# A change to a kernel

A Trainium2 kernel in Tile. Each change is traced through the code before it is run; then its result is given, and at the end why.

## The inputs

From the reference program:

~~~python
D_MODEL = 1024
BATCH = 1
SEQ = 2048
DEPTH = 1
HEAD_DIM = 64
MIX_WIDTH = D_MODEL
N_MIXERS = 4
HEADS_PER_MIXER = MIX_WIDTH // (N_MIXERS * HEAD_DIM)
GROUP_WIDTH = HEADS_PER_MIXER * HEAD_DIM
N_HEADS_TOTAL = N_MIXERS * HEADS_PER_MIXER
QUERY_BLOCK = 128
NUM_BUCKETS = 32
REL_MAX_DIST = 2048
DILATED_CONFIGS = ((128, 1), (512, 4), (2048, 16))
SWA_WINDOW = 128
SWA_KV_HEADS = HEADS_PER_MIXER // 2
DIFF_QK_DIM = HEAD_DIM // 2
CMP_LEN = 32
CMP_STRIDE = 16
CMP_HIDDEN = 256
SLC_BLOCK = 64
SLC_TOPK = 16
NSA_WINDOW = 512
NSA_BRANCHES = 3
RMS_EPS = 1e-6
NEG_INF = -1e30
FORCE_SELECT = 1e9
TINY = 1e-30
PROJ_SIZES = (
    GROUP_WIDTH, GROUP_WIDTH, GROUP_WIDTH,
    GROUP_WIDTH, SWA_KV_HEADS * HEAD_DIM, SWA_KV_HEADS * HEAD_DIM,
    GROUP_WIDTH, GROUP_WIDTH, GROUP_WIDTH,
    GROUP_WIDTH, HEAD_DIM, HEAD_DIM, HEAD_DIM, HEAD_DIM, HEAD_DIM, HEAD_DIM,
    HEADS_PER_MIXER * NSA_BRANCHES,
    MIX_WIDTH,
)
PROJ_WIDTH = sum(PROJ_SIZES)
def setup_inputs(seed: int = 0) -> dict:
    key = jax.random.key(seed)
    ks = jax.random.split(key, 15)
    nrm = lambda k, shape, sc: sc * jax.random.normal(k, shape, jnp.float32)
    return {
        'x': nrm(ks[0], (BATCH, SEQ, D_MODEL), 1.0),
        'rel_bias_table': nrm(ks[1], (NUM_BUCKETS, N_HEADS_TOTAL), 0.5),
        'norm_w': 1.0 + nrm(ks[2], (DEPTH, D_MODEL), 0.02),
        'w_in': nrm(ks[3], (DEPTH, D_MODEL, PROJ_WIDTH), D_MODEL ** -0.5),
        'w_out': nrm(ks[4], (DEPTH, MIX_WIDTH, D_MODEL), MIX_WIDTH ** -0.5),
        'qk_gain': 1.0 + nrm(ks[5], (DEPTH, 8, HEAD_DIM), 0.02),
        'qk_gain_diff': 1.0 + nrm(ks[6], (DEPTH, 2, DIFF_QK_DIM), 0.02),
        'attn_sinks': nrm(ks[7], (DEPTH, HEADS_PER_MIXER), 1.0),
        'diff_lambda': nrm(ks[8], (DEPTH, 4, DIFF_QK_DIM), 0.1),
        'diff_subln': 1.0 + nrm(ks[9], (DEPTH, HEAD_DIM), 0.02),
        'cmp_pos': nrm(ks[10], (DEPTH, 2, CMP_LEN, HEAD_DIM), 0.02),
        'cmp_w1': nrm(ks[11], (DEPTH, 2, CMP_LEN * HEAD_DIM, CMP_HIDDEN), (CMP_LEN * HEAD_DIM) ** -0.5),
        'cmp_b1': nrm(ks[12], (DEPTH, 2, CMP_HIDDEN), 0.02),
        'cmp_w2': nrm(ks[13], (DEPTH, 2, CMP_HIDDEN, HEAD_DIM), CMP_HIDDEN ** -0.5),
        'cmp_b2': nrm(ks[14], (DEPTH, 2, HEAD_DIM), 0.02),
    }
def setup_inputs(seed=0):
    import zlib
    import numpy as np
    out = dict(_drawn_inputs(seed))
    spreads = {}
    factors = {'norm_w': 5.385,
     'qk_gain': 8.0,
     'qk_gain_diff': 8.0,
     'attn_sinks': 8.0,
     'diff_lambda': 4.771,
     'diff_subln': 8.0,
     'cmp_pos': 8.0,
     'cmp_b1': 8.0,
     'cmp_b2': 8.0}
    for name, (base, spread) in spreads.items():
        noise = np.random.default_rng([zlib.crc32(name.encode()), seed]).standard_normal(out[name].shape)
        drawn = base * np.exp(spread * noise) if base else spread * noise
        out[name] = __import__('jax').numpy.asarray(drawn.astype(out[name].dtype))
    for name, factor in factors.items():
        out[name] = (out[name] * factor).astype(out[name].dtype)
    return out
~~~

## The kernel

This version passes the check below. Parts that the changes do not touch are left out, as marked.

~~~python
import math
from contextlib import ExitStack
import numpy as np
import concourse.bass as bass
import concourse.tile as tile
from concourse import mybir
from concourse._compat import with_exitstack
from concourse.masks import make_identity
F32 = mybir.dt.float32
F32R = mybir.dt.float32r
BF16 = mybir.dt.bfloat16
AF = mybir.ActivationFunctionType
# ... lines 13 to 15 left out
D = 1024
NT = S // 128
KT = D // 128
# ... lines 19 to 24 left out
QKV = {
    "C": list(range(1280, 2048)),
    "D": (list(range(2048, 2304)) + list(range(2432, 2496)) + list(range(2560, 2624)) + list(range(2304, 2432))
# ... lines 28 to 31 left out
GATE = {"C": (0, 164), "D": (164, 444), "A": (444, 608), "B": (608, 1024)}
COLS = {g: QKV[g] + [2700 + i for i in range(*GATE[g])] for g in QKV}
NORM = {"C": (16, 32), "D": (6, 64), "A": (8, 64), "B": (6, 64)}
VAT = {"C": (512, 4), "D": (512, 2), "A": (512, 4), "B": (384, 2)}
# ... lines 36 to 38 left out
for _n, _l in (("full", 2175), ("win", 767), ("b", 383), ("a1", 383), ("a4", 383), ("a16", 255), ("cmp", 16 * 159)):
# ... lines 40 to 47 left out
def _onehot():
    d = np.arange(2175) - 127
    parts = [(d, d >= 0)]
    d = np.arange(767) - 127
    parts.append((d, (d >= 0) & (d <= 511)))
    d = np.arange(383) - 127
    parts.append((d, (d >= 0) & (d <= 127)))
    parts.append((d, (d >= 0) & (d <= 128)))
    parts.append((d * 4, (d >= 0) & (d <= 128)))
    d = np.arange(255) - 127
    parts.append((d * 16, (d >= 0) & (d <= 128)))
    d = (np.arange(16)[:, None] + 16 * (np.arange(159)[None, :] - 31) - 31).reshape(-1)
    parts.append((d, d >= 0))
    oh = np.zeros((97, LB), np.float32)
    at = 0
    for dist, ok in parts:
# ... lines 64 to 87 left out
def tile_hybrid_heads(ctx, tc, a):
    nc = tc.nc
    PE, V, A, G = nc.tensor, nc.vector, nc.scalar, nc.gpsimd
    sy = nc.sync
    ctx.enter_context(tc.manual_schedule())
    const = ctx.enter_context(tc.tile_pool(name="const", bufs=1))
    dram = ctx.enter_context(tc.tile_pool(name="dram", bufs=1, space=bass.MemoryType.DRAM))
    ps_j = ctx.enter_context(tc.tile_pool(name="ps_j", bufs=2, space=bass.MemoryType.PSUM))
    ps_s = ctx.enter_context(tc.tile_pool(name="ps_s", bufs=2, space=bass.MemoryType.PSUM))
    ps_t = ctx.enter_context(tc.tile_pool(name="ps_t", bufs=3, space=bass.MemoryType.PSUM))
    ps_o = ctx.enter_context(tc.tile_pool(name="ps_o", bufs=1, space=bass.MemoryType.PSUM))
    T = dict(PE=0.0, ACT=0.0, DVE=0.0, POOL=0.0, SP=0.0, DMA=0.0)
    ring = {"s": [0.0] * 2, "pt": [0.0] * 3, "j": [0.0] * 2, "o": [0.0]}
    nxt = dict.fromkeys(ring, 0)
    waiting = []
    urgent = []
    fillers = []
    INF = 1e18
    def op(eng, ns, after=0.0):
        T[eng] = max(T[eng], after) + ns
        return T[eng] + 120.0
# ... lines 109 to 112 left out
    def vv(n):
        return 1.042 * n + 68.0
    def mv(dst, src, after=0.0):
        sy.dma_start(dst, src)
        T["SP"] = max(T["SP"], T["PE"], after) + 475.0
        T["DMA"] = max(T["DMA"], T["SP"] + 650.0) + 4.0 * math.prod(dst.shape) / 360.0
        return T["DMA"] + 1900.0
    class Later:
        def __init__(self, ready, f):
            self.ready, self.f = ready, f
        def run(self):
            if self.f is not None:
                f, self.f = self.f, None
                f()
    def defer(ready, f):
        h = Later(ready, f)
        waiting.append(h)
        return h
    def urg():
        return max(urgent[0][0], at("pt"), free("th", 2) if urgent[0][2] else 0.0)
    def soon():
        return min([h.ready for h in waiting if h.f is not None] + [urg() for u in urgent[:1]] + [INF])
    def poll():
        again = True
        while again:
            again = False
            if urgent and urg() <= T["PE"] + 60.0:
                T["PE"] = max(T["PE"], urg())
                urgent.pop(0)[1]()
                again = True
            for h in list(waiting):
                if h.f is None:
                    waiting.remove(h)
                elif h.ready <= T["PE"]:
# ... lines 147 to 151 left out
    def take(tag):
        while at(tag) == INF:
# ... lines 154 to 156 left out
        ring[tag][k] = INF
        return tag, k
    def give(slot, t):
        ring[slot[0]][slot[1]] = t
    def force():
        h = min((h for h in waiting if h.f is not None), key=lambda h: h.ready, default=None)
        if urgent and (h is None or urgent[0][0] < h.ready and urg() < INF):
            urgent.pop(0)[1]()
# ... lines 165 to 170 left out
    def alloc(tag, bufs):
        r = released.setdefault(tag, [])
        while free(tag, bufs) == INF:
            force()
        t = free(tag, bufs)
        r.append(INF)
        return tag, len(r) - 1, t
    def release(h, t):
        released[h[0]][h[1]] = t
    count = {}
    def stored_one(*key):
        count[key] = count.get(key, 0) + 1
    def have(g, p):
        return count.get(("T", g, p), 0) == SPLITS[g] and count.get(("V", g, p), 0) == 4
# ... lines 185 to 209 stand in the diff
            need = fill_need()
            if need <= T["PE"]:
                fill_step()
            else:
                T["PE"] = max(T["PE"], min(need, soon()))
            poll()
    def drain():
        poll()
        while waiting or urgent:
            until = soon()
            while T["PE"] < until and fill_need() <= T["PE"]:
                fill_step()
            T["PE"] = max(T["PE"], min(until, fill_need()))
            poll()
    def drive(units, nbuf=3, depth=2):
# ... lines 225 to 234 left out
        while len(us) < len(units) or steps or tq or pq or cq:
            poll()
            while not steps and len(us) < len(units) and (
                    len(us) < depth or tdone[len(us) - depth] == len(us[len(us) - depth]["banks"])):
                new_unit()
            now = T["PE"] + 60.0
# ... lines 241 to 243 left out
            if pq and (not cq or pq[0][1] < len(us[pq[0][0]]["banks"]) - 1):
                k, bi = pq[0]
                r = max(us[k]["pready"].get(bi, INF), us[k].get("values", float)())
                cand.append((max(r, at("o")) if bi == 0 else r, 1))
            if tq and len(pq) < nbuf:
                k, bi = tq[0]
                r = us[k]["ready"](bi)
                if r is not None:
# ... lines 252 to 254 left out
            fn = fill_need()
            if fn < INF:
# ... lines 257 to 260 left out
            else:
                c = min(cand) if cand else (INF, 9)
                if soon() < c[0]:
                    T["PE"] = max(T["PE"], soon())
                    continue
            T["PE"] = max(T["PE"], c[0])
            if c[1] == 0:
                k, r, ot = cq.pop(0)
                us[k]["close"](ot)
            elif c[1] == 1:
                k, bi = pq.pop(0)
                u = us[k]
                prods(u, bi)
                if bi == len(u["banks"]) - 1:
# ... lines 275 to 277 left out
                    e = op("ACT", av(u["n"] * 128), T["PE"] + 120.0)
                    give(u["slot"], e)
                    cq.append((k, e, ot))
            elif c[1] == 2:
                k, bi = tq.pop(0)
# ... lines 283 to 285 left out
            elif c[1] == 3:
                steps.pop(0)[1]()
            else:
                fill_step()
    def turn_bank(u, bi):
        tr, rows, _ = u["banks"][bi]
        slot = take("pt")
# ... lines 293 to 302 left out
        def low():
            V.tensor_tensor(pl[:rows, :n], ps[:rows, :n], ph[:rows, :n], op=OP.subtract)
            e2 = op("DVE", vv(n), e)
            give(slot, e2)
            u["pready"][bi] = e2
        defer(e, low)
    def prods(u, bi):
        ph, pl = u["split"].pop(bi)
# ... lines 311 to 326 left out
    def o_turn(ot, n, dst, wt=None):
        slot = take("pt")
# ... lines 329 to 336 left out
        e = op("DVE", vv(n * 64), e)
        give(slot, e)
        if wt is not None:
# ... lines 340 to 358 left out
    GROUPS = {"C": [0, 0, 4, 4], "A": [1, 1, 5, 5], "B": [2, 2, 6], "D": [3, 3, 7, None]}
    fvec = dram.tile([16, LB], F32, name="fvec")
    TT = {(g, j): dram.tile([256, S], F32, name="t%s%d" % (g, j))
          for g in "CDAB" for j in range(len(GROUPS[g])) if GROUPS[g][j] is not None}
    TC = [dram.tile([128, 16, 128], F32, name="tc%d" % i) for i in range(2)]
    VV = {g: dram.tile([S, VAT[g][1] * 128], F32, name="vv" + g) for g in "CDAB"}
    dg_d = dram.tile([S, 12], F32, name="dg_d")
    gate_d = dram.tile([S, D], F32, name="gate_d")
    y_d = {g: dram.tile([S, 256], F32, name="y" + g) for g in "ABCD"}
    yp_d = dram.tile([S, 256], F32, name="yp_d")
    acc_d = dram.tile([S, D], F32, name="acc_d")
# ... lines 370 to 372 left out
    def raw(t):
# ... lines 374 to 376 left out
        return mv(dst, bass.AP(tensor=v.tensor, offset=v.offset, ap=[[1, 128], [1, width]]))
    def small_constants():
# ... lines 379 to 382 left out
        dl = px.tile([128, 512], F32, name="sq", bufs=1)
# ... lines 384 to 394 left out
    def bias_vectors(bp):
# ... lines 396 to 408 left out
        yield mv(oh, a["onehot"])
        for c0 in range(0, LB, 512):
            n = min(512, LB - c0)
            fs = bp.tile([16, 512], F32, name="fs", bufs=4)
            yield lambda: at("s")
# ... lines 414 to 418 left out
            e = op("DVE", vv(n), e)
            give(slot, e)
            mv(fvec[:, c0:c0 + n], fs[:, :n])
    wb = const.tile([128, 16 * WMAX], F32R, name="wb")
    px = ctx.enter_context(tc.tile_pool(name="px", bufs=2))
    progress = {}
    def project(g, first=None):
# ... lines 426 to 436 left out
        def x_load(t, c):
            xt = px.tile([128, 512], F32, name="xt")
            X[t, c] = (xt, mv(xt, a["xt"][t][:, c * 512:(c + 1) * 512], xt_ready.get((t - 1, c), 0.0)))
        def x_split(t, c):
            xt, e = X[t, c]
            h = px.tile([128, 512], F32R, name="xh", bufs=3)
            l = px.tile([128, 512], F32R, name="xl", bufs=3)
            G.tensor_scalar(h, xt, 1.0, 0.0, op0=OP.mult, op1=OP.add)
            e = op("POOL", 600.0, e)
            G.tensor_tensor(l, xt, h, op=OP.subtract)
# ... lines 447 to 449 left out
        def w_load(i, after=0.0):
            hf, k = divmod(i, KT)
            lo, hi = CH[hf]
            if first:
                rw = first.tile([128, 512], F32, name="raw0", bufs=16)
            else:
                rw = px.tile([128, 512], F32, name="raw", bufs=4)
            raws[i] = (rw, mv(rw[:, :hi - lo], a["w_" + g][k][:, lo:hi], after))
            wready[hf, k] = INF
            defer(raws[i][1], lambda: w_split(i))
        depth = 16 if first else 4
        def w_split(i):
            hf, k = divmod(i, KT)
            lo, hi = CH[hf]
            rw, e = raws[i]
# ... lines 465 to 467 left out
            A.activation(h[:, lo:hi], rw[:, :hi - lo], AF.Copy, scale=nw[:, k:k + 1])
            e = op("ACT", av(hi - lo, 1), e)
            def low():
                V.scalar_tensor_tensor(l[:, lo:hi], rw[:, :hi - lo], nw[:, k:k + 1], h[:, lo:hi],
                                       op0=OP.mult, op1=OP.subtract)
                wready[hf, k] = op("DVE", vv(hi - lo), e)
                if i + depth < 2 * KT:
                    w_load(i + depth, wready[hf, k])
            defer(e, low)
        def row_scale(t):
            xr = first.tile([128, D], F32, name="xr", bufs=2)
            r = mv(xr, a["x"][t * 128:(t + 1) * 128, :])
            def go():
                sq = first.tile([128, D], F32, name="sqx", bufs=1)
                ss = px.tile([128, 2], F32, name="ssx")
                A.activation(sq, xr, AF.Square, accum_out=ss[:, 0:1])
                e = op("ACT", av(D, 1), r)
                G.tensor_scalar(ss[:, 0:1], ss[:, 0:1], 1.0 / D, EPS, op0=OP.mult, op1=OP.add)
                G.tensor_tensor(rr[:, t:t + 1], ss[:, 0:1], expo[:, 0:1], op=OP.pow)
# ... lines 487 to 490 left out
            return defer(r, go)
        def evac_qk(t, ps, e, st, keep):
# ... lines 493 to 495 left out
            hs = alloc("sq", 1)
            sq = px.tile([128, 512], F32, name="sq", bufs=1)
            A.activation(sq[:, :nn], st[:, :nn], AF.Square)
            e = op("ACT", av(nn), e)
            if g == "D":
                A.activation(st[:, nn:512], st[:, nn:512], AF.Copy, scale=rr[:, t:t + 1])
                op("ACT", av(128, 1))
            ss = px.tile([128, 16], F32, name="ss")
            def two():
                V.tensor_reduce(ss[:, :nh], sq[:, :nn].rearrange("p (h d) -> p h d", d=dh), AX.X, OP.add)
                e2 = op("DVE", vv(nn), e)
                release(hs, e2)
                G.tensor_scalar(ss[:, :nh], ss[:, :nh], r2[:, 0 if dh == 32 else 1, t:t + 1], EPS,
                                op0=OP.mult, op1=OP.add)
                G.tensor_tensor(ss[:, :nh], ss[:, :nh], expo[:, :nh], op=OP.pow)
                G.tensor_scalar(ss[:, :nh], ss[:, :nh], rr[:, t:t + 1], 0.0, op0=OP.mult, op1=OP.add)
                e3 = op("POOL", 700.0 + 174.0 * nh, e2)
                def three():
                    G.tensor_tensor(st[:, :nn].rearrange("p (h d) -> p h d", d=dh),
                                    st[:, :nn].rearrange("p (h d) -> p h d", d=dh),
                                    ss[:, :nh].unsqueeze(2).broadcast_to([128, nh, dh]), op=OP.mult)
# ... lines 517 to 520 left out
                chain.append(defer(e3, three))
            chain.append(defer(e, two))
        chain = []
        def run_chain():
            while chain:
                chain.pop(0).run()
        def values(t, ps, lo, e, then):
# ... lines 528 to 530 left out
            hd = alloc("vst", 2)
            vs = px.tile([128, 4, 128], F32R, name="vst")
            A.activation(vs[:, :nv, 0:64], vp, AF.Copy, scale=r1)
            e = op("ACT", av(nv * 64, 1), max(e, hd[2]))
            def low():
                V.scalar_tensor_tensor(vs[:, :nv, 64:128], vp, r1, vs[:, :nv, 0:64], op0=OP.mult, op1=OP.subtract)
                e2 = op("DVE", vv(nv * 64), e)
                then(e2)
                def go():
                    release(hd, mv(VV[g][rows, :], raw(vs)[:, :nv].rearrange("p h d -> p (h d)")))
                    stored_one("V", g, t // 4)
                defer(e2, go)
            defer(e, low)
        def gates(t, ps, e):
            rows = slice(t * 128, (t + 1) * 128)
            e0 = max(ve, 512)
            hd = alloc("gst", 2)
            gt = px.tile([128, 420], F32, name="gst")
            A.activation(gt[:, :w - e0], ps[:, e0 - 512:w - 512], AF.Copy, scale=rr[:, t:t + 1])
            e = op("ACT", av(w - e0, 1), max(e, hd[2]))
            ng = g1 - g0
            def go():
                if g == "D":
                    mv(dg_d[rows, :], gt[:, 0:12])
                release(hd, mv(gate_d[rows, g0:g1], gt[:, w - e0 - ng:w - e0]))
                stored_one("gates")
            defer(e, go)
            return e
        def turn(t3, j, gi, keep):
# ... lines 560 to 565 left out
            if j == len(GROUPS[g]) - 1:
                for _, hk in keep:
                    release(hk, e)
            def split(src, dst, gc, e):
                hd = alloc("th", 2)
                th = px.tile([128, 512], F32R, name="th")
                tl = px.tile([128, 512], F32R, name="tl")
                A.activation(th, src, AF.Copy, scale=gc)
                e = op("ACT", av(512, 1), max(e, hd[2]))
                def low():
                    V.scalar_tensor_tensor(tl, src, gc, th, op0=OP.mult, op1=OP.subtract)
                    e2 = op("DVE", vv(512), e)
                    def go():
                        mv(dst[0:128, s4], raw(th))
                        release(hd, mv(dst[128:256, s4], raw(tl)))
                        stored_one("T", g, t3 // 4)
                    defer(e2, go)
                    give(slot, e2)
                defer(e, low)
            if gi is not None:
# ... lines 586 to 604 stand in the diff
        for i in range(depth):
            w_load(i)
        if first:
            scales = {t: row_scale(t) for t in range(2)}
        for c in range(2):
            x_split(0, c)
        keep = []
        for t in range(NT):
            yield 0.0
            progress[g] = t
            if first and t == 8:
                for h in scales.values():
                    h.run()
            hk = alloc("stqk", 5)
            st = px.tile([128, 512], F32, name="stqk", bufs=5)
            keep.append((st, hk))
            for ci, (lo, hi) in enumerate(CH):
                n = hi - lo
                ps = None
                for k in range(KT):
                    if (t, k // 4) not in xt_ready:
                        x_split(t, k // 4)
                    yield lambda: max(at("j") if ps is None else 0.0, xt_ready[t, k // 4], wready.get((ci, k), INF))
                    if ps is None:
# ... lines 629 to 651 left out
                if ci == 0:
                    evac_qk(t, ps, e, st, keep)
                    if va < 512:
                        values(t, ps, 0, T["ACT"], lambda e, slot=slot: give(slot, e))
                    else:
                        give(slot, T["ACT"] + 120.0)
                else:
                    e = gates(t, ps, e)
                    if va >= 512:
                        values(t, ps, 512, e, lambda e, slot=slot: give(slot, e))
                    else:
                        give(slot, e)
            if t % 4 == 3:
                keep = []
            if first and t == 2:
                for need in bias_vectors(first):
                    yield need
    def load_k(th, tl, g, j, r0):
        for i, t_ in enumerate((th, tl)):
            for half in range(2):
                e = mv(raw(t_)[half * 64:half * 64 + 64], TT[g, j][i * 128 + r0:i * 128 + r0 + 64, :])
        return e
    def load_q(tq, src, r0, c0, n):
        for i in range(2):
            e = mv(raw(tq)[i * 64:i * 64 + 64], src[i * 128 + r0:i * 128 + r0 + 64, c0:c0 + n])
        return e
    def load_v(dst, g, col):
        return mv(raw(dst), dv(VV[g])[:, :, col * 128:(col + 1) * 128])
    def row_steps(pool, tag, bufs, q, kst, H, t, need, done, mask=None, free=None):
# ... lines 681 to 683 left out
        def chunk(ci, k0):
            if ci == 0:
                st["row"] = pool.tile([128, S], F32, name=tag, bufs=bufs)
                if free:
                    free[0] = INF
# ... lines 689 to 692 left out
            np_ = len(kst) + (mask is not None)
            for i, k in enumerate(kst):
                PE.matmul(ps[:, :n], lhsT=q(), rhs=k[:, k0:k0 + n], start=(i == 0), stop=(i == np_ - 1))
            if mask is not None:
# ... lines 697 to 700 left out
            e = op("DVE", vv(n), e)
            give(slot, e)
            if k0 + n == nk:
# ... lines 704 to 706 left out
                defer(e, lambda: done(st["row"], nm, nk, e))
# ... lines 708 to 721 left out
    def group_c():
      with tc.tile_pool(name="cs", bufs=1) as cs, tc.tile_pool(name="cw", bufs=2) as cw:
# ... lines 724 to 728 left out
        def q_load(h, t0):
            j, r0 = h // 2, (h % 2) * 64
            for m in range(2):
                qq = cw.tile([128, 256], F32R, name="Q%d" % m)
                for c in range(4):
                    e = mv(raw(qq)[c * 32:(c + 1) * 32],
# ... lines 735 to 738 left out
        def k_load(h, k0, n):
            j, r0 = h // 2, (h % 2) * 64
            for m in range(2):
                for c in range(4):
                    e = mv(raw(Km[m])[c * 32:(c + 1) * 32, k0:k0 + n],
# ... lines 744 to 746 left out
        def v_load(h, p):
            vs = cs.tile([128, 4, 128], F32R, name="VS", bufs=6)
            e = mv(raw(vs), dv(VV["C"])[:, 4 * p:4 * p + 4, h * 128:(h + 1) * 128])
            VS[h, p] = vs
            tm["v"] = e
        def make(h, t0):
            rows, part = {}, {}
# ... lines 754 to 771 left out
            def done(i, m):
                def f(row, nm, nk, e):
                    A.activation(row[:, :nk], row[:, :nk], AF.Exp, bias=nm, accum_out=den[:, i, m:m + 1])
                    e = op("ACT", av(nk, 2), e)
                    (rows if m == 0 else part)[i] = row
                    if m == 1:
                        defer(e, lambda: mix(i, e))
                return f
            def mix(i, e):
# ... lines 781 to 785 left out
                for k0 in range(0, nk, 1024):
                    n = min(1024, nk - k0)
                    V.scalar_tensor_tensor(rows[i][:, k0:k0 + n], part[i][:, k0:k0 + n], ra[:, 1:2],
                                           rows[i][:, k0:k0 + n], op0=OP.mult, op1=OP.add)
                    rt[i] = op("DVE", vv(n))
# ... lines 791 to 795 left out
            s1 = [(lambda: 0.0 if have("C", t0 // 4) else INF, setup)]
# ... lines 797 to 804 left out
            def close(ot):
# ... lines 806 to 809 left out
                sq = cw.tile([128, 64], F32, name="sqo", bufs=1)
                ss = rd[:, 2:4]
                def rest():
                    for i in range(2):
                        A.activation(sq, O[:, i], AF.Square, accum_out=ss[:, i:i + 1])
                    e2 = op("ACT", 2 * av(64, 1), e)
                    G.tensor_scalar(ss, ss, 1.0 / 64, EPS, op0=OP.mult, op1=OP.add)
                    G.tensor_tensor(ss, ss, expo[:, :2], op=OP.pow)
                    G.tensor_tensor(O, O, ss.unsqueeze(2).broadcast_to([128, 2, 64]), op=OP.mult)
                    G.tensor_tensor(O, O, subln.unsqueeze(1).broadcast_to([128, 2, 64]), op=OP.mult)
                    e3 = op("POOL", 1400.0, e2)
                    last.append(defer(e3, lambda: mv(dv(y_d["C"])[:, t0:t0 + 2, h * 64:h * 64 + 64], O)))
                while last:
                    last.pop(0).run()
                last.append(defer(e, rest))
            return unit(cw, s1, causal_banks(rows, t0, lambda b: VS[h, b // 4][:, b % 4, :]), 2, ready, close)
        last, pbfree = [], [0.0]
        drive([(lambda h=h, t0=t0: make(h, t0)) for h in range(4) for t0 in range(0, 16, 2)])
        drain()
# ... lines 829 to 867 stand in the diff
            po = ps_j.tile([128, 512], F32, name="j")
            for c in range(8):
                rw, e = raws[c]
                yield max(e, tready[c // 2])
                for i in range(2):
# ... lines 873 to 882 stand in the diff
            V.tensor_tensor(h2, hx, hx, op=OP.mult)
            V.tensor_scalar(h2, h2, 0.044715, 1.0, op0=OP.mult, op1=OP.add)
            V.tensor_tensor(h2, h2, hx, op=OP.mult)
            e = op("DVE", 1500.0, e)
            give(slot, e)
            A.activation(h2, h2, AF.Tanh, scale=GELU_C)
            e = op("ACT", av(256), e)
            yield e
            V.scalar_tensor_tensor(h2, h2, 1.0, hx, op0=OP.add, op1=OP.mult)
            V.tensor_scalar(h2, h2, 0.5, None, op0=OP.mult)
            e = op("DVE", 600.0, e)
            st = {}
            def turn_h():
                slot = take("pt")
# ... lines 897 to 901 left out
                st["e"] = op("DVE", vv(256), e)
                give(slot, st["e"])
            urgent.append((e, turn_h, False))
            yield lambda st=st: max(st.get("e", INF), at("j"))
# ... lines 906 to 912 left out
            e = op("DVE", vv(64), e)
            give(slot, e)
        kc, vc = tok
        A.activation(sq, kc, AF.Square, accum_out=ss)
        e = op("ACT", av(64, 1), e)
        G.tensor_scalar(ss, ss, 1.0 / 64, EPS, op0=OP.mult, op1=OP.add)
        G.tensor_tensor(ss, ss, expo[:, 0:1], op=OP.pow)
        e = op("POOL", 500.0, e)
        yield e
        for i in range(2):
            V.tensor_scalar(kd[:, i * 64:(i + 1) * 64], kc, ss, None, op0=OP.mult)
        e = op("DVE", 280.0, e)
        st = {}
        def turn_k():
            slot = take("pt")
            ps = ps_t.tile([128, 512], F32, name="pt")
            PE.transpose(ps[:, 0:128], kd, ident)
            e = op("PE", 107.0) + 60.0
            A.activation(KCH, ps[:, 0:128], AF.Copy, scale=gcol(8))
            e = op("ACT", av(128, 1), e)
            V.scalar_tensor_tensor(KCL, ps[:, 0:128], gcol(8), KCH, op0=OP.mult, op1=OP.subtract)
            st["e"] = op("DVE", vv(128), e)
            give(slot, st["e"])
        urgent.append((e, turn_k, False))
        yield lambda: st.get("e", INF)
# ... lines 938 to 946 stand in the diff
        mv(sg, dv(dg_d))
        A.activation(sg, sg, AF.Tanh, scale=0.5)
        V.tensor_scalar(sg, sg, 0.5, 0.5, op0=OP.mult, op1=OP.add)
        sg4 = sg.rearrange("p t (h b) -> p t h b", b=3)
        selT = dk.tile([128, 8, 128], BF16, name="selT")
        last = []
        def closing(f):
            while last:
                last.pop(0).run()
            last.append(f)
        with tc.tile_pool(name="dq", bufs=1) as dq, tc.tile_pool(name="dw", bufs=2) as dw:
            KWH = dq.tile([128, S], F32R, name="KWH")
            KWL = dq.tile([128, S], F32R, name="KWL")
# ... lines 960 to 964 left out
            def q_load(t):
                for h in range(4):
                    Qh[t, h] = dw.tile([128, 256], F32R, name="DQ%d" % h)
                    qready[t] = load_q(Qh[t, h], TT["D", h // 2], (h % 2) * 64, t * 128, 256)
            q_load(0)
            for h in range(4):
                v = fvec[12 + h:13 + h, SEG["cmp"]:SEG["cmp"] + 1]
# ... lines 972 to 974 left out
            load_k(KWH, KWL, "D", 2, 64)
            for h in range(4):
                tm["w"] = hankel(HW[h], 12 + h, "win", 640)
            tm["v"] = load_v(VW, "D", 1)
            def qt(h, t):
                return Qh[t // 2 * 2, h][:, (t % 2) * 128:(t % 2 + 1) * 128]
            def weigh(ot, t, br, den, Y, first):
# ... lines 982 to 988 left out
                if not first:
                    G.tensor_tensor(dst, dst, o4, op=OP.add)
                    e = op("POOL", 690.0, e)
                    closing(defer(e, lambda: mv(yp_d[t * 128:(t + 1) * 128, :], Y)))
            def cmp_unit(t, Ys):
                n = 32 * ((8 * t + 8 + 31) // 32)
                st = {}
                def scores():
# ... lines 997 to 1013 left out
                    e = op("DVE", 4 * vv(n), e)
                    give(slot, e)
# ... lines 1016 to 1022 left out
                    defer(e, weights)
# ... lines 1024 to 1031 left out
            def choose(t, P, den, n):
# ... lines 1033 to 1059 left out
                def turn_ng():
# ... lines 1061 to 1063 left out
                    e2 = op("PE", 107.0) + 60.0
                    V.tensor_copy(selT[:, t - 8, :], pt[:, 0:128])
                    give(slot, op("DVE", vv(128), e2))
                urgent.append((e + 4000.0, turn_ng, False))
            def win_unit(t, Ys):
# ... lines 1069 to 1072 left out
                def scores(h, c):
# ... lines 1074 to 1090 left out
                    e = op("DVE", vv(m), e)
                    give(slot, e)
                    if c == nch - 1:
# ... lines 1094 to 1100 left out
                        defer(e, weights)
# ... lines 1102 to 1117 left out
        with tc.tile_pool(name="ds", bufs=1) as ds_, tc.tile_pool(name="dx", bufs=2) as dx:
# ... lines 1119 to 1125 left out
            def q_load(h, t0):
                Qc[h, t0] = dx.tile([128, 512], F32R, name="Qs")
                qready[h, t0] = load_q(Qc[h, t0], TT["D", h // 2], (h % 2) * 64, t0 * 128, 512)
            q_load(0, 0)
            load_k(KSH, KSL, "D", 2, 0)
            tm["h"] = hankel(H, 12, "full", S)
            load_v(VS, "D", 0)
# ... lines 1133 to 1175 left out
    def group_ab():
      with tc.tile_pool(name="as", bufs=1) as as_, tc.tile_pool(name="aw", bufs=2) as aw:
# ... lines 1178 to 1191 left out
        def v_load(n):
            h, r, q0 = ORDER[n]
            hd = alloc("AV", 4)
# ... lines 1195 to 1205 left out
        def make_a(n):
# ... lines 1207 to 1283 left out
            def close(ot):
# ... lines 1285 to 1288 left out
                if r > 1:
                    def back():
# ... lines 1291 to 1296 left out
                        e2 = T["DMA"] + 1900.0
# ... lines 1298 to 1316 left out
        pend, held = [], {}
        def join(h, e):
            R = [res[h, r] for r in (1, 4, 16)]
# ... lines 1320 to 1337 left out
            def two(e1):
# ... lines 1339 to 1341 left out
                e2 = op("DVE", 500.0, e1)
# ... lines 1343 to 1350 left out
                for i in (2, 1):
                    V.tensor_tensor(R[0][:, :, 0:64], R[0][:, :, 0:64], R[i][:, :, 0:64], op=OP.add)
                    e2 = op("DVE", vv(1024), e3 if i == 1 else 0.0)
# ... lines 1354 to 1367 left out
        def b_load(g, t0):
            hd = alloc("BK", 3)
# ... lines 1370 to 1383 left out
            Bs[g, t0] = (KHb, KLb, Vb, Qb, lo, hd)
        def b_more():
            while len(Bs) < len(BORDER) and free("BK", 3) < INF:
                b_load(*BORDER[len(Bs)])
        blast = []
        def make_b(n):
# ... lines 1390 to 1396 left out
            def scores(i):
# ... lines 1398 to 1414 left out
                for j in range(2):
# ... lines 1416 to 1418 left out
                    e = op("DVE", vv(n), e)
                give(slot, e)
# ... lines 1421 to 1430 left out
                defer(e, weights)
# ... lines 1432 to 1438 left out
            def close(ot):
# ... lines 1440 to 1454 left out
                while blast:
                    blast.pop(0).run()
                blast.append(defer(e, store))
            need = lambda: max(at("s"), bready.get((g, t0), INF))
            u = unit(aw, [(lambda: 0.0, setup), (need, lambda: scores(0)), (need, lambda: scores(1))], banks, 4,
                     lambda bi: st.get(bi), close)
            def after():
                release(Bs[g, t0][5], T["PE"])
# ... lines 1463 to 1468 left out
        until(lambda: have_all("B"))
# ... lines 1470 to 1472 left out
    def out_proj(gs, c0, last):
        W, wready = {}, {}
        CH = [(k, c) for c in range(2) for k in range(4)]
        def w_load(i, after=0.0):
            k, c = CH[i]
            rw = px.tile([128, 512], F32, name="raw", bufs=4)
            e = mv(rw, a["w_out"][c0 + k * 128:c0 + (k + 1) * 128, c * 512:(c + 1) * 512], after)
            wready[CH[i]] = INF
            defer(e, lambda: w_split(i, rw))
        def w_split(i, rw):
            h, l = wb[:, 1024 * i:1024 * i + 512], wb[:, 1024 * i + 512:1024 * i + 1024]
            A.activation(h, rw, AF.Copy, scale=0.5)
            e = op("ACT", av(512))
            W[CH[i]] = (h, l)
            def low():
                V.scalar_tensor_tensor(l, rw, 0.5, h, op0=OP.mult, op1=OP.subtract)
                wready[CH[i]] = op("DVE", vv(512), e)
                if i + 4 < 8:
                    w_load(i + 4, wready[CH[i]])
            defer(e, low)
        Z, R, zready = {}, {}, {}
        def there(t):
            if not last:
                return T["PE"] if "D" in grouped else INF
            return T["PE"] if "A" in grouped and stored.get(t // 2 * 2, 0) == 2 else INF
        def load(t):
            rows = slice(t * 128, (t + 1) * 128)
            yt = px.tile([128, 512], F32, name="xt")
            for i, g in enumerate(gs):
                mv(yt[:, i * 256:(i + 1) * 256], y_d[g][rows, :])
            gt = px.tile([128, 512], F32, name="raw", bufs=4)
            Z[t] = (yt, gt, mv(gt, gate_d[rows, c0:c0 + 512]))
        def r_load(t):
            rows = slice(t * 128, (t + 1) * 128)
            for c in range(2):
                hk = alloc("stqk", 5)
                R[t, c] = (px.tile([128, 512], F32, name="stqk", bufs=5), hk)
                mv(R[t, c][0], (acc_d if last else a["x"])[rows, c * 512:(c + 1) * 512])
        def gate(t):
            yt, gt, e = Z[t]
            hd = alloc("sq", 1)
            th = px.tile([128, 512], F32, name="sq", bufs=1)
            A.activation(th, gt, AF.Tanh, scale=0.5)
            e = op("ACT", av(512), e)
            Z[t] = (yt, INF)
            def rest():
                V.scalar_tensor_tensor(th, th, 1.0, gt, op0=OP.add, op1=OP.mult)
                e2 = op("DVE", vv(512), e)
                G.tensor_tensor(yt, yt, th, op=OP.mult)
                urgent.append((op("POOL", 1250.0, e2), lambda: turn(t), False))
                Z[t] = (yt,)
                release(hd, T["POOL"])
            defer(e, rest)
        def turn(t):
# ... lines 1527 to 1532 left out
            yh = px.tile([128, 512], F32R, name="xh", bufs=3)
            yl = px.tile([128, 512], F32R, name="xl", bufs=3)
# ... lines 1535 to 1537 left out
            zready[t] = INF
            def low():
                V.tensor_tensor(yl, ps, yh, op=OP.subtract)
                zready[t] = op("DVE", vv(512), e)
                give(slot, zready[t])
            defer(e, low)
        for i in range(4):
            w_load(i)
        yield lambda: there(0) if count.get(("gates",), 0) == 64 else INF
        yield lambda: max(wready.get(c, INF) for c in CH)
        load(0)
        r_load(0)
        yield Z[0][2]
        gate(0)
        yield lambda: there(1)
        load(1)
        for t in range(NT):
            for c in range(2):
                ps = None
                for k in range(4):
                    yield lambda: max(zready.get(t, INF), wready.get((k, c), INF), at("j") if ps is None else 0.0)
                    if ps is None:
# ... lines 1560 to 1571 left out
                    if c == 1 and k == 1 and t + 2 < NT and there(t + 2) < INF:
                        load(t + 2)
                xr, hk = R[t, c]
                V.tensor_tensor(xr, ps, xr, op=OP.add)
                e = op("DVE", vv(512), e)
                give(slot, e)
                def go(xr=xr, hk=hk, t=t, c=c):
                    release(hk, mv((a["out"] if last else acc_d)[t * 128:(t + 1) * 128, c * 512:(c + 1) * 512], xr))
                defer(e, go)
            if t + 2 < NT and (t + 2) not in Z:
                yield lambda t=t: there(t + 2)
                load(t + 2)
    with tc.tile_pool(name="first", bufs=1) as fp:
        small_constants()
# ... lines 1586 to 1599 stand in the diff
    print('#',T['PE']/1e3)
    group_ab()
    print('#',T['PE']/1e3)
    until(lambda: not fillers)
    drain()
    print('#',T['PE']/1e3)
def host_arrays(inputs):
    f = lambda n: np.ascontiguousarray(np.asarray(inputs[n]))
    x = f("x")[0]
    onehot, blk, sel = _consts()
    import ml_dtypes
    w = f("w_in")[0].reshape(KT, 128, -1)
    g = f("qk_gain")[0].T
    gd = np.tile(f("qk_gain_diff")[0].T, (4, 1))
# ... lines 1614 to 1616 left out
    arrs = {
        "x": x,
        "xt": np.ascontiguousarray(x.reshape(NT, 128, KT, 128).transpose(0, 3, 2, 1)).reshape(NT, 128, D),
        "norm_w": np.ascontiguousarray(f("norm_w")[0].reshape(KT, 128).T),
# ... lines 1621 to 1638 left out
def kernel(**inputs):
# ... lines 1640 to 1646 left out
    aps["out"] = nc.dram_tensor("out_0_dram", (S, D), F32, kind="ExternalOutput").ap()
# ... lines 1648 to 1650 left out
    return r.results[0]["out_0_dram"].reshape(1, S, D)
~~~

## The check

Each version is built for the chip and then run in the instruction-level simulator with its race detector on. The run must end, and the outputs must be finite and agree with the reference within bounds. A version can fail by a data race, a semaphore race, a deadlock, NaN or inf, wrong values, a read of memory that it has not written, or a refusal by the build. The simulator fills memory that was never written with NaN and refuses most reads of bytes that still belong to an earlier tile. Tile gives a tile its slot at its first write; tiles of one tag take their slots in the order in which the code first writes them, while other ready work may be reordered; a deadlock over slots is found when the kernel is built.

## Change 1, to the kernel above

~~~diff
--- before.py
+++ after.py
@@ -185,25 +185,28 @@
     def have_all(g):
         return all(have(g, p) for p in range(4))
     SPLITS = {"C": 4, "A": 4, "B": 3, "D": 5}
-    def fill_need():
-        while fillers:
-            f = fillers[0]
+    side = []
+    def step_need(q):
+        while q:
+            f = q[0]
             if f[2] is None:
-                try:
-                    f[2] = next(f[1])
-                except StopIteration:
-                    fillers.pop(0)
-                    continue
+                fill_next(q)
+                continue
             return f[2]() if callable(f[2]) else f[2]
         return INF
-    def fill_step():
-        f = fillers[0]
+    def fill_next(q):
+        f = q[0]
         try:
             f[2] = next(f[1])
         except StopIteration:
-            fillers.pop(0)
-    def start(name, gen):
-        fillers.append([name, gen, None])
+            q.pop(0)
+    def fill_need():
+        return min(step_need(side), step_need(fillers))
+    def fill_step():
+        a_, b_ = step_need(side), step_need(fillers)
+        fill_next(side if a_ <= max(b_, T["PE"]) else fillers)
+    def start(name, gen, q=None):
+        (fillers if q is None else q).append([name, gen, None])
     def until(cond):
         poll()
         while not cond():
@@ -586,19 +589,21 @@
                 split(ps, TT[g, j], gcol(gi), e)
                 return
             def version(v, e):
-                xs = px.tile([128, 512], F32, name="raw", bufs=4)
+                hd = alloc("sq", 1)
+                xs = px.tile([128, 512], F32, name="sq", bufs=1)
                 V.tensor_tensor(xs.rearrange("p (l c) -> p c l", l=16), ps.rearrange("p (c l) -> p c l", l=16),
                                 post[:, v * 16:(v + 1) * 16].unsqueeze(1).broadcast_to([128, 32, 16]), op=OP.add)
-                e = op("DVE", vv(512), e)
+                e = op("DVE", vv(512), max(e, hd[2]))
+                if v:
+                    give(slot, e)
                 def go():
                     p = t3 // 4
-                    mv(TC[v][:, :, p * 32:(p + 1) * 32], xs.rearrange("p (l c) -> p l c", l=16))
+                    e2 = mv(TC[v][:, :, p * 32:(p + 1) * 32], xs.rearrange("p (l c) -> p l c", l=16))
+                    release(hd, e2)
                     stored_one("T", g, p)
+                    if v == 0:
+                        defer(e2, lambda: version(1, e2))
                 defer(e, go)
-                if v == 0:
-                    version(1, e)
-                else:
-                    give(slot, e)
             version(0, e)
         for c in range(2):
             x_load(0, c)
@@ -829,39 +834,35 @@
     KCH = const.tile([128, 128], F32R, name="KCH")
     KCL = const.tile([128, 128], F32R, name="KCL")
     VC = const.tile([128, 128], F32R, name="VC")
-    def compress():
-        yield lambda: 0.0 if have_all("D") else INF
-        held, parts = [], []
-        for i in range(3):
-            held.append(alloc("stqk", 5))
-            parts.append(px.tile([128, 512], F32, name="stqk", bufs=5))
+    def compress(cm):
+        parts = [cm.tile([128, 512], F32, name="part%d" % i) for i in range(3)]
         hx, h2 = parts[0][:, 0:256], parts[0][:, 256:512]
         hT, b1 = parts[1][:, 0:256], parts[1][:, 256:512]
         w2, kd = parts[2][:, 0:128], parts[2][:, 128:256]
         b2, sq = parts[2][:, 256:320], parts[2][:, 320:384]
         tok = [parts[2][:, 384:448], parts[2][:, 448:512]]
-        ss = px.tile([128, 16], F32, name="ss")[:, 0:1]
+        ss = cm.tile([128, 1], F32, name="css")
         for ti in range(2):
             stacks, tready = {}, {}
             def tokens(q):
-                xt = px.tile([128, 512], F32, name="xt").rearrange("p (k c) -> p k c", k=4)
+                xt = cm.tile([128, 512], F32, name="xt", bufs=4).rearrange("p (k c) -> p k c", k=4)
                 sh = q // 2
                 src = TC[sh][ti * 64:ti * 64 + 64].rearrange("p (k e) c -> p k e c", e=2)
                 for h in range(2):
                     tready[q] = mv(xt[h * 64:h * 64 + 64, :, 0:128 - sh], src[:, (q % 2) * 4:(q % 2) * 4 + 4, h, sh:128])
                 stacks[q] = xt
-            for q in range(2):
+            for q in range(4):
                 tokens(q)
             mv(b1, bc_row(a["cmp_b1"][ti], 256))
             mv(b2, bc_row(a["cmp_b2"][ti], 64))
             mv(w2.rearrange("p (k d) -> p k d", k=2), a["cmp_w2"][ti].rearrange("(k p) d -> p k d", p=128))
             raws = {}
             def load(c):
-                rw = px.tile([128, 512], F32, name="raw", bufs=4)
+                rw = cm.tile([128, 512], F32, name="raw", bufs=16)
                 e = mv(rw.rearrange("p (k f) -> p k f", k=2),
                        a["cmp_w1"][ti, c * 256:(c + 1) * 256, :].rearrange("(k p) f -> p k f", p=128))
                 raws[c] = (rw, e)
-            for c in range(4):
+            for c in range(8):
                 load(c)
             yield lambda: at("j")
             slot = take("j")
@@ -873,10 +874,6 @@
                     PE.matmul(po[0:127, 0:256], lhsT=stacks[c // 2][:, (c % 2) * 2 + i, 0:127],
                               rhs=rw[:, i * 256:(i + 1) * 256], start=(c == 0 and i == 0), stop=(c == 7 and i == 1))
                     op("PE", 427.0)
-                if c + 4 < 8:
-                    load(c + 4)
-                if c % 2 and c < 4:
-                    tokens(c // 2 + 2)
             e = T["PE"] + 120.0
             V.memset(hx, 0.0)
             V.tensor_tensor(hx[0:127], po[0:127, 0:256], b1[0:127], op=OP.add)
@@ -938,9 +935,7 @@
         A.activation(VC[:, 0:64], vc, AF.Copy)
         e = op("ACT", av(64))
         V.tensor_tensor(VC[:, 64:128], vc, VC[:, 0:64], op=OP.subtract)
-        e = op("DVE", vv(64), e)
-        for hk in held:
-            release(hk, e)
+        op("DVE", vv(64), e)
     def group_d():
       with tc.tile_pool(name="dk", bufs=1) as dk:
         sg = dk.tile([128, 16, 12], F32, name="sg")
@@ -1586,14 +1581,16 @@
         start("C", project("C", fp))
         until(lambda: progress.get("C", 0) >= 8)
     start("D", project("D"))
-    start("cmp", compress())
     start("A", project("A"))
     start("B", project("B"))
     start("CD", out_proj("CD", 512, False))
     start("AB", out_proj("AB", 0, True))
     print('#',T['PE']/1e3)
     group_c()
-    until(lambda: not any(f[0] in ("D", "cmp") for f in fillers))
+    until(lambda: have_all("D"))
+    with tc.tile_pool(name="cm", bufs=1) as cm:
+        start("cmp", compress(cm), side)
+        until(lambda: not side)
     print('#',T['PE']/1e3)
     group_d()
     grouped.add("D")
~~~

### Trace

1. Hunks in order.
   - Hunk 1 splits the filler queue: `side` is added, `step_need(q)` and `fill_next(q)` take a queue, and `fill_need`/`fill_step` pick between `side` and `fillers`.
   - Hunk 2 moves `version` from tag "raw" (bufs 4, no alloc) to tag "sq" (bufs 1, with alloc). Version 1 now runs after version 0's store, so the "pt" PSUM slot is held longer.
   - Hunk 3 gives `compress` a pool `cm`: three `part` tiles, `css`, "xt" bufs 4, "raw" bufs 16. All loads are issued up front, and the wait on D is removed.
   - Hunk 4 removes the refills `load(c + 4)` and `tokens(c // 2 + 2)`.
   - Hunk 5 removes the release of `held`.
   - Hunk 6 starts `compress` on `side` after `until(lambda: have_all("D"))`, inside the `cm` pool. Projection A follows D directly in `fillers`.

2. Queue logic. With `side` empty, `step_need(side)` is INF. `fill_step` takes `side` only if `a_ <= max(b_, T["PE"])`. Could that index an empty list? It needs `b_` or `T["PE"]` to be INF. `until` and `drain` call `fill_step` only after `fill_need() <= T["PE"]`, and `drive` guards its fill candidate with `if fn < INF`. So, while anything is left to run, `b_` is finite and `fillers` is chosen. With both live, say a_=INF and b_=5, `fillers` runs; with a_ ≤ PE, `side` runs. A popped generator leaves the next entry with `f[2] is None`, which `step_need` starts. `fill_next` always sets `f[2]` or pops, so the loop ends.

3. Can evaluating one queue invalidate the other's need? `step_need(fillers)` may start a generator after `a_` is computed. The first stretch of `project` runs `x_load`, `w_load`, `x_split` and then `yield 0.0`; `out_proj` runs `w_load` and yields. Neither takes "j", so `at("j")` seen for `side` still holds.

4. "j" sharing. `compress` does `yield lambda: at("j")`, `slot = take("j")`, then yields before its first matmul, and A may now run in that gap. Suppose compress takes ring slot 0 and project A slot 1. A's tile may be written first and get the other physical buffer. Does that block? The ring value of a slot turns finite only through `give`, called after its readers are issued, so both buffers' old readers precede both writes in the code. When A gives slot 1 and comes round to slot 0, `at("j")` is INF until compress gives. Compress waits there only on DMA times. Two buffers, two live tiles; no cycle. Each [128,512] F32 tile is one 2 KiB bank, so the interleaved accumulation groups sit in different banks and neither `start` clears the other's bits, by the PSUM rules in the Trainium skill's page "PSUM — Partial Sum Buffer".

5. "sq" users: `evac_qk`, `version`, `gate`, and `dl` in `small_constants`, which is a setup use. After `alloc("sq", 1)`, each of the first three writes its tile in the next engine instruction, so slot order equals alloc order. Is a release always reachable? `evac_qk` releases in `two`, `version` in `go`, `gate` in `rest`. All three are deferred handlers, and none allocates before its release. `alloc` loops on `force()`, which runs the earliest. Thus version 0 at t=3 waits for `two`, writes, stores and releases. An `evac_qk` of t=4 may slip in, and version 1 then forces that `two`. The chain is finite.

6. PSUM slot of `version`. `ps` must survive until version 1 reads it. `if v: give(slot, e)` gives it only then, so the ring entry is INF over the store. Other "pt" users call `take`, and 3 slots rotate; the fourth taker meets INF. `urg()` contains `at("pt")`, so urgent turns stay back, and `soon()` still sees the waiting `go` or version 1. Could version 1, on the stack inside `alloc`, force a handler that takes "pt" and meets its own slot? Of the deferred bodies printed, none takes "pt": `three` is partly hidden, and `turn_bank.low`, `rest`, `two` and `split`'s `go` do not. Urgent calls need `urg() < INF`. The inner lines of `take` and `force` are left out, so this rests on the visible guards.

7. Cross-engine order for version 1. Its vector write waits for the DMA that reads version 0's "sq". That DMA is already issued on SP before `release(hd, e2)`, and what it waits for is version 0's vector write, earlier still. No backward edge arises. The write-after-read is on one tile slot, so Tile places the wait on the DMA's completion.

8. Counts for D. Three `split`s plus two versions per p give `stored_one("T", ...)` five times; `SPLITS["D"]` is 5. So `have_all("D")` implies both TC stores for p=0..3 are issued before `compress` reads TC. DRAM tiles are tracked, so reads follow writes.

9. Moved read of `dg_d`. Formerly `group_d` waited for D's generator to end; now only for T and V counts. Is the `dg_d` store of t=15 issued before `mv(sg, dv(dg_d))`? In D, `va` is 512 (`VAT["D"]`), so `gates` runs before `values(t, ps, 512, e, ...)`. The gate `go` is deferred with the earlier ready time; the V store is deferred only after `low`, later. `poll` walks `waiting` in order and `force` takes the minimum, so the gate store precedes the fourth V count. All 16 are in place.

10. `compress` by trips. ti=0: `tokens(0..3)` fill four "xt" slots, eight loads fill raw slots 0..7. Trip c=0 reads stacks[0], c=4 stacks[2], c=7 stacks[3]; all exist. ti=1: raw slots 8..15 are fresh; the four "xt" writes wait for ti=0's matmuls, all issued earlier. `sh=1` writes columns 0:127, and the matmul reads 0:127. `b1`, `b2`, `w2` are rewritten after their ti=0 readers. `hx` is cleared whole by `V.memset(hx, 0.0)`. `kd` is written in both halves before `turn_k`. Lines 906 to 912, which fill `tok`, are left out; the layout of `parts` is unchanged.

11. New operand `css`, [128,1] F32 in SBUF: accumulator output, GpSimd in/out, then vector pointer scalar. A whole tile is passed in place of a slice; whole tiles such as `h, xt` go in elsewhere as tensors. As a shape it is [P,1], legal per the Trainium skill's VectorE page.

12. Space and lifetime. `cm` needs 6 + 8 + 32 KiB and `css`, about 46 KiB, opened after `cs`/`cw` close. Those held [128,S] rows of 8 KiB, the two `Km` operands and 12 KiB of "VS"; the exact sum is hidden, but 46 KiB looks smaller. `cm` closes when `side` is empty, by when both urgent turns have run (`yield lambda: st.get("e", INF)`), so no late instruction touches it.

13. A and B now may finish before D's mixer. `out_proj("CD")` then waits on `"D" in grouped`. Its writes into `wb` begin only after B's generator ends, hence after B's last matmul is issued. px tags "raw" and "xt" lose two unaccounted users, which removes pressure. Removed `held` has no remaining use in the printed lines.

14. Weighing. No step yields a certain or likely fault. The riskiest new access is version 1's read of `ps` after version 0's store, closed by `if v: give(slot, e)`; next is the `dg_d` read, closed by `gates` preceding `values`. Remaining doubt lies in hidden lines of `force` and `take`, and in the pool totals. The forecast is that the version will pass.

Verdict before the run: it passes the check (chance of passing: 82 in 100).

### Result

The version passed the check.

## Why change 1 passed

A near version deadlocked:

~~~text
DeadlockException: Deadlock detected!
Tile s_6373 (needed by I-6374, InstMatmult from kernel.py::698) is waiting for a slot of tag 's' (without tag= or offset=, a tile's tag is its name) of pool 'ps_s' (bufs=2); all of that tag's slots are held by s_6361, s_6364.
Tile raw_6351 (needed by I-6352, InstTensorTensor from kernel.py::593) is waiting for a slot of tag 'raw' (without tag= or offset=, a tile's tag is its name) of pool 'px' (bufs=4); all of that tag's slots are held by raw_6296, raw_6301, raw_6325, raw_6328.
If the tiles on a line above must be live at the same time, raise bufs= for their tag or give some of them another tag.
  line 1643, in kernel: with tile.TileContext(nc) as tc:
~~~

From that version to this one:

~~~diff
--- before.py
+++ after.py
@@ -590,17 +590,19 @@
                 return
             def version(v, e):
-                xs = px.tile([128, 512], F32, name="raw", bufs=4)
+                hd = alloc("sq", 1)
+                xs = px.tile([128, 512], F32, name="sq", bufs=1)
                 V.tensor_tensor(xs.rearrange("p (l c) -> p c l", l=16), ps.rearrange("p (c l) -> p c l", l=16),
                                 post[:, v * 16:(v + 1) * 16].unsqueeze(1).broadcast_to([128, 32, 16]), op=OP.add)
-                e = op("DVE", vv(512), e)
+                e = op("DVE", vv(512), max(e, hd[2]))
+                if v:
+                    give(slot, e)
                 def go():
                     p = t3 // 4
-                    mv(TC[v][:, :, p * 32:(p + 1) * 32], xs.rearrange("p (l c) -> p l c", l=16))
+                    e2 = mv(TC[v][:, :, p * 32:(p + 1) * 32], xs.rearrange("p (l c) -> p l c", l=16))
+                    release(hd, e2)
                     stored_one("T", g, p)
+                    if v == 0:
+                        defer(e2, lambda: version(1, e2))
                 defer(e, go)
-                if v == 0:
-                    version(1, e)
-                else:
-                    give(slot, e)
             version(0, e)
         for c in range(2):
~~~

The delicate place is `version`, whose last calls can run after D's projection has ended. The change drops the "cmp" filler between D and A, which held A back with `yield lambda: 0.0 if have_all("D") else INF`. A's opening `for i in range(depth): w_load(i)` can now put four "raw" tiles in flight while a D `version` is pending.

In the near version `xs` was a fifth "raw" tile, taken with no `alloc`. The message shows its vector write I-6352 waiting while four raw tiles hold the tag. These are likely A's weights. If so, each is freed by its `w_split`, whose `low` is a vector instruction emitted later, so it stands behind I-6352. The matmul's "s" tile is likely stuck because its evacuations are also vector work.

Here `hd = alloc("sq", 1)` runs before the write and forces deferred work until the previous holder's readers are emitted, and `release(hd, e2)` follows the store. With one slot, version 1 must follow version 0's store: `defer(e2, lambda: version(1, e2))`. The rule comes from the message and the code: under `tc.manual_schedule()`, when the release of the slot that a write needs comes from an instruction on that write's own engine, or from one that waits for work behind the write there, it must be emitted ahead of that write.

On a chip. No chip run of this version is shown, and a pass in the simulator leaves that open.

The trace in hindsight. The forecast was right. Step 5 decided it: "sq" allocations are accounted and their releases reachable. The trace never derived the danger removed, D's late `version` against A's four weight loads; step 13 only says that lost "raw" users "removes pressure".

Step 6 is false: "Urgent calls need `urg() < INF`". The printed test is `h is None or urgent[0][0] < h.ready and urg() < INF`, so with no deferred work left an urgent call runs unchecked.

Steps 6, 10 and 12 rested partly on left-out lines. The pass settles, for this run, the doubts about `take`, `force` and pool space.

To carry over. When a change lets one phase's loads start before an earlier phase's deferred work is emitted, list every tile tag both use and check that each write into it comes after the emitted release of the slot it needs.
